# A change to a kernel

A Trainium2 kernel in raw Bass. Each change is traced through the code before it is run; then its result is given, and at the end why.

## The inputs

From the reference program:

~~~python
D_MODEL = 1024
BATCH = 1
SEQ = 512
DEPTH = 1
DEC_BATCH = 8
DEC_SEQ = 1
PAST_LEN = 1024
PAGE_SIZE = 128
MIX_WIDTH = D_MODEL
RWKV_WIDTH = MIX_WIDTH // 2
RWKV_HEAD = 64
RWKV_HEADS = RWKV_WIDTH // RWKV_HEAD
W_LORA = 64
A_LORA = 64
G_LORA = 128
RWKV_COLS = 3 * RWKV_WIDTH + W_LORA + A_LORA + G_LORA
SWA_WIDTH = MIX_WIDTH - RWKV_WIDTH
SWA_HEAD = 64
SWA_HEADS = SWA_WIDTH // SWA_HEAD
SWA_KV_HEADS = 2
KV_WIDTH = SWA_KV_HEADS * SWA_HEAD
SWA_COLS = SWA_WIDTH + 2 * KV_WIDTH
IN_COLS = RWKV_COLS + SWA_COLS
WINDOW = 128
BLOCK = 128
ROPE_THETA = 10000.0
MEM_TOKENS = 256
X_HEADS = 4
X_HEAD = 128
X_WIDTH = X_HEADS * X_HEAD
N_GROUPS = 4
EXPERTS_PER_GROUP = 8
TOP_K = 2
EXPERT_HIDDEN = 128
NORM_EPS = 1e-5
GN_EPS = 64e-5
L2_EPS = 1e-12
kernel_name = 'hymba_rwkv7_swa_sink_hmoe_step'
F32 = jnp.float32
~~~

The reference program's inputs, by name, type and shape:

~~~text
x_prompt: float32 [1, 512, 1024]
x_sample: float32 [8, 1, 1024]
mem_prompt: float32 [1, 256, 1024]
state_rwkv_shift: float32 [1, 8, 1792]
state_rwkv_wkv: float32 [1, 8, 8, 64, 64]
cache_swa_k: float32 [1, 8, 128, 2, 64]
cache_swa_v: float32 [1, 8, 128, 2, 64]
cache_mem_k: float32 [1, 8, 256, 4, 128]
cache_mem_v: float32 [1, 8, 256, 4, 128]
norm_mix: float32 [1, 1024]
w_in: float32 [1, 1024, 2560]
mu_shift: float32 [1, 1792]
w_decay0: float32 [1, 512]
w_decay_up: float32 [1, 64, 512]
a0: float32 [1, 512]
w_a_up: float32 [1, 64, 512]
w_g_up: float32 [1, 128, 512]
k_k: float32 [1, 512]
k_a: float32 [1, 512]
r_k: float32 [1, 8, 64]
ln_x_w: float32 [1, 512]
ln_x_b: float32 [1, 512]
attn_sink: float32 [1, 8]
w_out: float32 [1, 1024, 1024]
norm_cross: float32 [1, 1024]
norm_mem: float32 [1, 1024]
w_cq: float32 [1, 1024, 512]
w_ck: float32 [1, 1024, 512]
w_cv: float32 [1, 1024, 512]
w_co: float32 [1, 512, 1024]
norm_ffn: float32 [1, 1024]
w_group_router: float32 [1, 1024, 4]
b_group_router: float32 [1, 4]
w_expert_router: float32 [1, 1024, 32]
b_expert_router: float32 [1, 32]
w_exp_gate: float32 [1, 4, 8, 1024, 128]
w_exp_up: float32 [1, 4, 8, 1024, 128]
w_exp_down: float32 [1, 4, 8, 128, 1024]
norm_final: float32 [1024]
~~~

## The kernel

This version passes the check below. Parts that the changes do not touch are left out, as marked.

~~~python
from contextlib import ExitStack
import numpy as np
import concourse.bass as bass
from concourse import mybir
F32 = mybir.dt.float32
I32 = mybir.dt.int32
U32 = mybir.dt.uint32
ALU = mybir.AluOpType
ACT = mybir.ActivationFunctionType
X = mybir.AxisListType.X
P = 128
D = 1024
KD = D // P
SEQ = 512
NS = 8
NT = SEQ + NS
HALF = NT // 2
TILES = SEQ // P
H = 8
HD = 64
PAIRS = H // 2
CH = 64
# ... lines 23 to 32 left out
NEG = -1e30
NE = 32
FH = 128
PAIRS_E = 2 * NT
BS = 64
BSHIFT = BS.bit_length() - 1
OVER = (PAIRS_E - 1) // BS
NBLK = NE + OVER
COUNT = max(NBLK, BS)
# ... lines 42 to 77 left out
Q_COLS = (slice(0, 256), slice(256, NT))
# ... lines 79 to 81 left out
CROSS_ORDER = (
    ("q", 0, 1), ("ot", 1), ("q", 1, 1), ("q", 2, 1), ("q", 3, 1),
    ("qrow", 0), ("xs", 0), ("q", 0, 0), ("xs", 1), ("xn", 0), ("qb", 0), ("q", 1, 0), ("xt", 0), ("xn", 1), ("qb", 1),
# ... lines 85 to 92 stand in the diff
def projected_rows():
    g = []
    for n, t in enumerate(OUT_ORDER):
# ... lines 96 to 99 left out
def bank_plan():
# ... lines 101 to 103 left out
    for what, n in FRONT_ORDER:
# ... lines 105 to 125 left out
    for what, t, n in RECUR_ORDER:
# ... lines 127 to 133 left out
        else:
            g += {"tok": [(("tok", t, i), "a") for i in range(3)],
                  "AB": [(("AB", t, n, e), "v") for e in range(2)],
# ... lines 137 to 143 stand in the diff
                  "Y": [(("Y", t, u), "a") for u in range(2)],
                  "sample": [],
# ... lines 146 to 169 left out
    for what, n, *half in CROSS_ORDER:
        g += {"q": [(("q", n, *half), "a")],
# ... lines 172 to 176 left out
              "cq": [],
              "qrow": [(("qrow",), "a")],
              "qb": [(("qb", n), "v")],
              "wc": [(("wc", n, i), "v") for i in range(0 if n < TILES else 1, 2)],
# ... lines 181 to 186 stand in the diff
              "coT": [(("coT", i), "v") for i in (0, 1)]}[what]
    g += [(("ranks",), "v"), (("slots",), "v")]
    return g
def small_kernel(nc, A, O):
    plan = bank_plan()
    place = {key: n for n, (key, _) in enumerate(plan)}
# ... lines 193 to 202 left out
    with ExitStack() as ctx:
        def sem(name):
            return ctx.enter_context(nc.semaphore(name))
        arena = ctx.enter_context(nc.sbuf_tensor("arena", [P, 53166], F32))
# ... lines 207 to 219 left out
        sel = region("sel", 5 * P).rearrange("p (a t) -> p a t", a=5)
# ... lines 221 to 225 left out
        small = region("small", 64)
# ... lines 227 to 240 left out
        PR = region("PR", RW * (NT + 1)).rearrange("p (j n) -> p j n", j=RW)
# ... lines 242 to 281 left out
        akv = ring[2][:, 1536:2048]
        Gt = ring[2][:, 2048:2560]
        WT = ring[2][:, 2560:3072].rearrange("p (c t) -> p c t", c=4)
        Ut = ring[2][:, 3072:3584]
        yT = hB
        SS = arena[:, at["hB"] + 2080:at["hB"] + 2080 + 2048].rearrange("p (i j) -> p i j", i=32)
        Stmp = ring[0][:, 0:2048].rearrange("p (i j) -> p i j", i=32)
        sv = ring[0][:, 3072:3072 + 5 * HD].rearrange("p (a j) -> p a j", a=5)
# ... lines 290 to 332 left out
        iota = misc[:, 0:COUNT]
        pair_no1 = misc[:, COUNT:COUNT + 10]
        valid = misc[:, COUNT + 10:COUNT + 15]
# ... lines 336 to 363 left out
        off = [0]
        def route_region(n, dt=None):
            v = hBf[:, off[0]:off[0] + n]
            off[0] += n
            return v if dt is None else v.bitcast(dt)
        T5 = TILES + 1
        J = 2 * T5
        cw = [route_region(T5) for _ in range(2)]
        eid = route_region(OVER + 1)
        eidI = route_region(OVER + 1, I32)
        pid = route_region(NBLK)
        pidI = route_region(NBLK, I32)
        tokI = route_region(NBLK, I32)
        tokP = route_region(PAIRED, I32)
        halfI = route_region(NBLK, I32)
        idg = [route_region(1, I32)[0:BS]]
        ids = [route_region(1, I32)]
        scrap = route_region(5)
# ... lines 382 to 409 stand in the diff
        pair_d = nc.dram_tensor("pair_d", (PAIRS_E, D), F32, kind="Internal").ap()
        half_rows = pair_d.rearrange("n (h d) -> (n h) d", h=2)
        ys_d = nc.dram_tensor("ys_d", (NS, 512), F32, kind="Internal").ap()
        full = sem("psum_full")
        evac = {"v": sem("emptied_by_vector"), "a": sem("emptied_by_scalar")}
# ... lines 415 to 446 left out
        s_bv = sem("bonus_applied")
        s_st = sem("state_ready")
# ... lines 449 to 454 stand in the diff
        s_rs = sem("y_deviations_inverted")
        s_fin = sem("y_final")
# ... lines 457 to 479 left out
        s_mk = sem("choices_ready")
        s_exp1 = sem("router_exponents_ready")
        s_exp2 = sem("router_exponentials_done")
# ... lines 483 to 488 stand in the diff
        s_free = sem("beyond_block_may_start")
        s_ow = sem("beyond_weights_loaded")
# ... lines 491 to 513 left out
        def reuse(pe, key):
            n = place[key]
            if n >= BANKS:
                for e, k in rank[plan[n - BANKS][0]]:
                    pe.wait_ge(evac[e], k)
            return bank(key)
        def filled(eng, key):
            eng.wait_ge(full, place[key] + 1)
            return bank(key)
        def done(eng, key, by="av"):
            for e, k in rank[key]:
                if e in by:
                    eng.wait_ge(evac[e], k)
# ... lines 527 to 548 left out
        for key, s, _, _ in loads:
# ... lines 550 to 559 left out
        def _(sp):
# ... lines 561 to 563 left out
            def load_first(i):
                key, s, src, k = loads[i]
                sp.dma_start(weights(key, k), src).then_inc(s_w[s], 16)
# ... lines 567 to 572 left out
            _, s, src, k = loads[0]
            sp.dma_start(weights(("w_in", 3))[:, :, 0:2 * P], src[:, :, 0:2 * P]).then_inc(s_wfirst, 16)
            sp.dma_start(weights(("w_in", 3))[:, :, 2 * P:], src[:, :, 2 * P:]).then_inc(s_w[s], 16)
            sp.dma_start(srow[0:NS, :], A["state_rwkv_shift"][0]).then_inc(s_par, 16)
            r = 0
            for name, n in PAR_ROWS:
                src = A[name][0]
                if name == "r_k":
                    src = src.rearrange("h d -> (h d)")
                sp.dma_start(prow[r:r + n, :], src.rearrange("(r c) -> r c", c=P)).then_inc(s_par, 16)
# ... lines 583 to 593 left out
            sp.dma_start(sinks[:, 0:H], bass.AP(row.tensor, row.offset, [[0, P], [1, H]])).then_inc(s_sink, 16)
            sp.dma_start(sinks[0:64, H:H + 1], bass.AP(row.tensor, row.offset, [[0, NS], [1, H], [1, 1]])) \
                .then_inc(s_sink, 16)
            for i in range(3, n_early):
                key, s, src, k = loads[i]
                prev = [l[0] for l in loads[:i] if l[1] == s][-1]
                sp.wait_ge(full, place[last_use[prev]] + 1)
                sp.dma_start(weights(key, k), src).then_inc(s_w[s], 16)
# ... lines 602 to 616 left out
            for a in range(5):
                src = vec_d[a].rearrange("b (h j) -> (b h) j", j=HD)
                src = bass.AP(src.tensor, src.offset, [[HD, NS * H], [0, 2], [1, HD]])
                sp.dma_start(sv[:, a, :], src).then_inc(s_svl, 16)
# ... lines 621 to 624 left out
            sp.wait_ge(s_ss, 8)
            sp.dma_start(O["sample_wkv"][0].rearrange("b h (u i) j -> (b h u) (i j)", u=2),
                         SS.rearrange("p i j -> p (i j)")).then_inc(s_sso, 16)
            sp.wait_ge(s_ss, 9)
# ... lines 629 to 649 left out
            def load_projection(i):
                key, s, src, k = loads[i]
                sp.dma_start(weights(key, k), src).then_inc(s_w[s], 16)
# ... lines 653 to 657 left out
            sp.dma_start(O["prompt_wkv"][0, 0].rearrange("h i j -> i h j"),
                         wkvO.rearrange("i (h j) -> i h j", h=H)).then_inc(s_wkvo, 16)
# ... lines 660 to 667 left out
            def memory_load(kv, b, dst, signal):
                src = A[f"cache_mem_{kv}"][0, b]
                sp.dma_start(dst, src.rearrange("(a p) h d -> p a (h d)", p=P)).then_inc(signal, 16)
# ... lines 671 to 678 left out
            for i in range(n_early + 2, n_early + 4):
                key, s, src, k = loads[i]
                if key == ("w_co",):
                    sp.wait_ge(full, place[("wo", OUT_ORDER[-1], 1)] + 1)
                sp.dma_start(weights(key, k), src).then_inc(s_w[s], 16)
# ... lines 684 to 700 left out
            sp.wait_ge(full, place[("wc", 1, 1)] + 1)
# ... lines 702 to 722 left out
            with sp.If(beyond > 0):
# ... lines 724 to 728 left out
                sp.wait_ge(s_free, OVER + 1)
# ... lines 730 to 740 left out
            sp.wait_ge(s_out, 16 * (2 + T5))
        @block.gpsimd
        def _(pool):
# ... lines 744 to 768 left out
            parts = [slice(i, i + 4) for i in range(0, 32, 4)]
            def along(i):
                return sv[:, i, :].unsqueeze(1).to_broadcast([P, 4, HD])
            def across(a, p):
                return a[:, p].unsqueeze(2).to_broadcast([P, 4, HD])
            for p in parts:
                tt(Stmp[:, p, :], SS[:, p, :], along(0), ALU.mult).then_inc(s_sa, 1)
            for p in parts:
                tt(SS[:, p, :], SS[:, p, :], along(3), ALU.mult).then_inc(s_pch, 1)
            pool.wait_ge(s_ssa, 1)
            pool.wait_ge(s_st, 4)
            for p in parts:
                tt(Stmp[:, p, :], along(1), across(ssa, p), ALU.mult).then_inc(s_pch, 1)
            for n, p in enumerate(parts):
                pool.wait_ge(s_pch, 9 + n)
                tt(SS[:, p, :], SS[:, p, :], Stmp[:, p, :], ALU.add).then_inc(s_pch, 1)
            for n, p in enumerate(parts):
                pool.wait_ge(s_pch, 17 + n)
                tt(Stmp[:, p, :], along(2), across(svv, p), ALU.mult).then_inc(s_pch, 1)
# ... lines 788 to 794 stand in the diff
                pool.wait_ge(sem, value)
                return pool.tensor_tensor(scrap[:, cell:cell + 1], scrap[:, 1:2], scrap[:, 1:2], ALU.add)
# ... lines 797 to 799 left out
            def scatter(src, rows, signal):
                pool.indirect_dma_start(half_rows, bass.IndirectOffsetOnAxis(rows.bitcast(U32), 0), src, None,
                                        bounds_check=2 * PAIRS_E - 1, oob_is_err=False).then_inc(signal, 16)
            def gather_pair(p):
                gather(xg[p % NXG], tokP[:, p:p + 1], s_gx[p % NXG])
            for p in range(NXG):
# ... lines 806 to 811 stand in the diff
                    pool.wait_ge(s_pX, 2 * p + 2)
                    gather_pair(p + NXG)
                pool.wait_ge(s_ay, b + 1)
                scatter(yb[b % NB3], halfI[:, b:b + 1], s_ys[b % NB3])
            pool.wait_ge(s_ys[0], 16 * (NE // NB3))
            pool.wait_ge(s_pX, NE)
            beyond = pool.value_load(eidI[0:1, OVER:OVER + 1], min_val=0, max_val=OVER)
            with pool.If(beyond > 0):
# ... lines 820 to 826 stand in the diff
                    gather(xg[0][0:BS], idg[0], s_ogx)
                    carried(s_oA, n * 3 + 3, 3)
# ... lines 829 to 833 left out
        def _(pe):
            last = [None]
            def mm(out, lhsT, rhs, start=True, stop=True):
                last[0] = pe.matmul(out, lhsT, rhs, start=start, stop=stop, skip_group_check=True)
# ... lines 838 to 840 left out
            def close():
                last[0].then_inc(full, 1)
# ... lines 843 to 931 left out
            def by_token(t, _):
                for i, src in enumerate((B0, B1, PR[:, 4:8, :])):
                    o = reuse(pe, ("tok", t, i))
                    off = 1 if i == 2 else 0
# ... lines 936 to 938 left out
            def turned_by_token():
                pe.wait_ge(s_prep, 4)
                pe.wait_ge(s_mix, 14)
                for i in range(6):
                    o = reuse(pe, ("svec", i))
                    for c in range(4):
                        src = (B0[:, c, SEQ:NT], B1[:, c, SEQ:NT], PR[:, 4 + c, 1 + SEQ:1 + NT], wS[:, c, :],
# ... lines 946 to 1008 left out
            def by_chunk(o, lhs, rhs, hs):
                for n, h in enumerate(hs):
                    for u in range(2):
                        rows = slice(CH * u, CH * u + CH)
                        mm(o[rows, n * CH:(n + 1) * CH], lhs(h)[rows, :], rhs(h)[rows, :])
                close()
            def level(t, k):
# ... lines 1016 to 1036 left out
                def X(h):
# ... lines 1038 to 1059 left out
            def final(h):
                return Xi[:, h, :] if h < 4 else Xj[1][:, h - 4, :]
            def last_products(t, _):
                done(pe, ("tokV", t))
                by_chunk(reuse(pe, ("akv", t)), lambda h: ABs[t % 2][:, h, 3, :],
                         lambda h: tokV[:, t, h * HD:(h + 1) * HD], range(H))
# ... lines 1066 to 1068 left out
                o = [reuse(pe, ("WT", t, u)) for u in range(2)]
                for c in range(4):
                    for u in range(2):
                        rows = slice(CH * u, CH * u + CH)
                        for e in range(2):
                            h = 2 * c + e
                            mm(o[u][64 * e:64 * e + 64, c * CH:(c + 1) * CH], tokXs[0][0][rows, h * HD:(h + 1) * HD],
                               final(h)[rows, :])
# ... lines 1077 to 1083 stand in the diff
                if n == 0:
                    pe.wait_ge(s_vz, 1)
                elif u == 0:
# ... lines 1087 to 1090 left out
                for c in range(4):
                    for e in range(2):
                        b = 64 * e
                        mm(o[e][tk:tk + 64, c * HD:(c + 1) * HD], WT[b:b + 64, c, tk:tk + 64], ST[b:b + 64, n, c, :])
                        if c == 3:
                            close()
            def state(t, u):
                tk = 64 * u
# ... lines 1099 to 1108 left out
            def outputs_begun(t, _):
                done(pe, ("U", t, 1, 1))
                o = [reuse(pe, ("Y", t, u)) for u in range(2)]
                for c in range(4):
                    for lhs, a in ((tokV[:, t, :], 2), (Ut, 0)):
                        for u in range(2):
                            rows = slice(CH * u, CH * u + CH)
                            for e in range(2):
                                h, to = 2 * c + e, 64 * (e ^ u)
# ... lines 1118 to 1121 left out
            def outputs(t, _):
# ... lines 1123 to 1125 left out
                for c in range(4):
                    for e in range(2):
                        for u in range(2):
                            b, to = 64 * e, 64 * (e ^ u)
# ... lines 1130 to 1200 left out
            def head_variances(t, _):
# ... lines 1202 to 1204 left out
                for c in range(4):
                    src = ysq[:, c, :] if t < TILES else ysqS[:, c, :]
# ... lines 1207 to 1457 left out
            pe.wait_ge(s_mk, 1)
# ... lines 1459 to 1507 left out
            def gate_up(b):
# ... lines 1509 to 1511 left out
                gate_up_products(bG[b % 2], xTe[p % 2][:, :, b % 2 * BS:b % 2 * BS + BS], we[b % NW]).then_inc(s_pG, 1)
# ... lines 1513 to 1554 left out
        def _(act):
            chain = [0]
            def link(ins):
                chain[0] += 1
                ins.then_inc(a_ch, 1)
                act.wait_ge(a_ch, chain[0])
            act.wait_ge(s_eps, 1)
            for t in range(TILES + 1):
# ... lines 1563 to 1566 left out
                act.activation(ms, ms, ACT.Sqrt, scale=1.0 / D, bias=small[0:R, 41:42]).then_inc(s_sq, 1)
            act.wait_ge(s_mem, 16)
            for t in range(2):
                ms = small[:, 5 + t:6 + t]
                link(act.activation(junk, memX[:, t, :], ACT.Square, accum_out=ms))
                act.activation(ms, ms, ACT.Sqrt, scale=1.0 / D, bias=small[:, 41:42]).then_inc(s_sq, 1)
# ... lines 1573 to 1576 left out
            def projected(key, o):
                _, j, s = key
# ... lines 1579 to 1648 left out
            for what, t, n in RECUR_ORDER:
# ... lines 1650 to 1690 left out
                elif what == "fin":
                    o = filled(act, ("akv", t))
                    act.copy(akv, o[:, :]).then_inc(evac["a"], 1)
# ... lines 1694 to 1724 left out
                elif what == "rstd":
                    lo, hi = GROUPS[t]
                    done(act, ("var", hi - 1))
                    act.activation(rs[:, lo:hi, :], rs[:, lo:hi, :], ACT.Sqrt, scale=1.0 / HD,
                                   bias=small[:, 40:41]).then_inc(s_dev, 1)
# ... lines 1730 to 1737 left out
            def row_norm(key, t):
# ... lines 1739 to 1742 left out
                act.activation(ms, ms, ACT.Sqrt, scale=1.0 / D, bias=small[0:R, 41:42]).then_inc(s_sq2, 1)
            def rows_written(t):
                R = tile_rows(t)
                n = NORM_ORDER.index(t)
                act.wait_ge(s_xn2, T5 + n + 1)
                act.dma_start(hn_d[t * P:t * P + R, :], xn[(T5 + n) % 2][0:R, :]).then_inc(s_hn[n % 2], 16)
            for t in OUT_ORDER:
                row_norm("wo", t)
            for what, n, *half in CROSS_ORDER:
# ... lines 1752 to 1779 left out
                elif what == "cq":
                    row_norm("wc", n)
                elif what == "ct":
                    rows_written(n)
                elif what == "csT":
                    exps(9, 32, 1, MT, False)
                elif what == "co":
# ... lines 1787 to 1795 stand in the diff
                act.wait_ge(s_pG, b + 1)
                act.activation(silu, bG[b % 2][:, 0:BS], ACT.Silu).then_inc(s_as, 1)
                act.wait_ge(s_pA, b + 1)
                act.copy(actT, bA[:, 0:BS]).then_inc(s_aa, 1)
# ... lines 1800 to 1803 left out
            beyond = act.value_load(eidI[0:1, OVER:OVER + 1], min_val=0, max_val=OVER)
            with act.If(beyond > 0):
                act.wait_ge(s_ys[0], 16 * (NE // NB3))
                with act.Fori(0, OVER) as n:
                    act.wait_ge(s_oP, n * 4 + 2)
                    act.activation(silu, bG[0][:, 0:BS], ACT.Silu).then_inc(s_oA, 1)
                    act.wait_ge(s_oP, n * 4 + 3)
                    act.copy(actT, bA[:, 0:BS]).then_inc(s_oA, 1)
# ... lines 1812 to 1816 left out
            for t in FINAL_ORDER:
# ... lines 1818 to 1827 left out
                act.activation(ms, ms, ACT.Sqrt, scale=1.0 / D, bias=small[0:R, 41:42]).then_inc(s_sq3, 1)
        @block.vector
        def _(dve):
            chain = [0]
            def link(ins):
                chain[0] += 1
                ins.then_inc(v_ch, 1)
                dve.wait_ge(v_ch, chain[0])
            tt, ts, stt = dve.tensor_tensor, dve.tensor_scalar, dve.scalar_tensor_tensor
            link(dve.memset(PR[:, :, 0:1], 0.0))
            link(dve.memset(small[:, 40:41], GN_EPS))
            dve.memset(small[:, 41:42], EPS).then_inc(s_eps, 1)
# ... lines 1840 to 1844 left out
            def memory_rows(t):
# ... lines 1846 to 1848 left out
                ts(memX[:, t, :], memX[:, t, :], ms, None, ALU.mult).then_inc(s_xn, 1)
# ... lines 1850 to 1898 left out
            def before_sums(c, mixed):
# ... lines 1900 to 1907 left out
                stt(B1[:, c, :], R_, pcol("r_k", c), K_, ALU.mult, ALU.mult).then_inc(s_rk, 1)
                link(dve.tensor_tensor_scan(cs[:, 0:SEQ], reset, sg[:, c, 0:SEQ], 0.0, ALU.mult, ALU.add))
                tt(chunked(tail[c % 2]), chunked(cs)[:, :, CH - 1:CH].to_broadcast([P, NCH, CH]), chunked(cs),
                   ALU.subtract).then_inc(s_cs, 1)
# ... lines 1912 to 1935 left out
            for what, n in FRONT_ORDER:
# ... lines 1937 to 1960 left out
                elif what == "turn":
                    dve.reciprocal(small[:, 8:40].rearrange("p (c n) -> p c n", c=4), PC).then_inc(s_inv, 1)
# ... lines 1963 to 1968 left out
            def softmax(n, rows, heads, W, sink):
# ... lines 1970 to 1976 left out
                ts(neg, mx, -1.0, None, ALU.mult).then_inc(s_max, 1)
            def normalise(n, rows, heads, W, sink):
# ... lines 1979 to 1988 left out
                tt(sm, sm, sums.unsqueeze(2).to_broadcast([rows, heads, W]), ALU.mult).then_inc(s_prob, 1)
            def window_tile(t):
# ... lines 1991 to 1993 left out
                for e in range(2):
                    for i in range(2):
                        o = filled(dve, ("s", t, e, i))
                        stt(sm[:, 4 * i + e:4 * i + e + 3:2, 0:W], o[:, 0:2 * W].rearrange("p (n s) -> p n s", n=2),
                            HD ** -0.5, band, ALU.mult, ALU.add).then_inc(evac["v"], 1)
            def sample_softmax():
# ... lines 2000 to 2003 left out
                ts(rows[:, 8:9], rows[:, 0:1], -1.0, None, ALU.mult).then_inc(s_smax, 1)
            def sample_normalise():
# ... lines 2006 to 2009 left out
                ts(sampleW[0:64, :], sampleW[0:64, :], rows[:, 16:17], None, ALU.mult).then_inc(s_sprob, 1)
            def y_final(g):
# ... lines 2012 to 2021 left out
                for c in range(4):
                    ins = stt(yT[:, c, lo:hi], yT[:, c, lo:hi], pcol("ln_x_b", c), PR[:, 8 + c, 1 + lo:1 + hi],
# ... lines 2024 to 2027 left out
            for what, t, n in RECUR_ORDER:
                hs = slice(n * HALF, (n + 1) * HALF)
                if what == "sample" and n == 0:
# ... lines 2031 to 2038 stand in the diff
                    tt(ropeT, o[:, 0:HALF], sinT[:, hs], ALU.mult).then_inc(evac["v"], 1)
                    link(tt(SQ[:, t, hs], SQ[:, t, hs], cosT[:, hs], ALU.mult))
# ... lines 2041 to 2049 left out
                elif what == "vk":
                    dve.memset(small[:, 43:44], 0.0).then_inc(s_rope, 1)
# ... lines 2052 to 2062 left out
                elif what == "AB":
# ... lines 2064 to 2069 left out
                    for e in range(2):
                        o = filled(dve, ("AB", t, n, e))
                        tt(ABs[t % 2][:, 4 * n + e:4 * n + e + 3:2, :, :],
                           o[:, :].rearrange("p (h a t) -> p h a t", h=2, a=4),
                           chunk_mask.unsqueeze(1).to_broadcast([P, 2, 4, CH]), ALU.mult).then_inc(evac["v"], 1)
                elif what == "N0":
                    for e in range(2):
                        o = filled(dve, ("N0", t, e))
                        tt(N0s[t][:, e:H:2, :], o[:, 0:256].rearrange("p (h t) -> p h t", h=4),
                           below.unsqueeze(1).to_broadcast([P, 4, CH]), ALU.mult).then_inc(evac["v"], 1)
# ... lines 2080 to 2086 stand in the diff
                    for u in range(2):
                        rows, other = slice(CH * u, CH * u + CH), slice(CH * (1 - u), CH * (1 - u) + CH)
                        ins = tt(Xi[other, 4:8, :], ABs[t % 2][rows, 4:8, 1, :], idb[rows], ALU.add)
                    ins.then_inc(s_st, 1)
                    dve.wait_ge(s_st, 2 * t + 2)
                elif what == "level":
                    xs = [x_half(n, q) if n < 4 else slice(0, 256) for q in range(2)]
# ... lines 2094 to 2106 left out
                        added(1)
                        added(0)
                    elif n > 3:
# ... lines 2110 to 2118 stand in the diff
                        done(dve, ("S", m // 2 if m % 2 else m // 2 - 1, (m + 1) % 2))
                    link(tt(ST[:, m + 1, :, :], ST[:, m, :, :],
# ... lines 2121 to 2128 stand in the diff
                    m = 2 * t + n
                    o = filled(dve, ("S", t, n))
                    tt(ST[:, m + 1, :, :], ST[:, m + 1, :, :], o[:, 0:256].rearrange("p (c i) -> p c i", c=4),
# ... lines 2132 to 2136 left out
                elif what == "mean":
                    R = tile_rows(t)
                    o = filled(dve, ("mean", t))
                    ts_ = slice(t * P, t * P + R)
# ... lines 2141 to 2158 left out
                elif what == "ssT":
                    o = filled(dve, ("ssT",))
                    ts(sampleW[0:64, :], o[0:64, 0:P], HD ** -0.5, None, ALU.mult).then_inc(evac["v"], 1)
# ... lines 2162 to 2190 left out
            def normed(n, t):
# ... lines 2192 to 2195 left out
                if n >= T5 + 2:
                    dve.wait_ge(s_hn[(n - T5) % 2], 16 * ((n - T5) // 2))
                ts(xn[n % 2][0:R, :], x[0:R, t, :], ms, None, ALU.mult).then_inc(s_xn2, 1)
            def gained(hkey, t, gi):
                R = tile_rows(t)
                for i in range(2):
                    o = filled(dve, (hkey, t, i))
                    g = gains[:, gi, 4 * i:4 * i + 4].unsqueeze(2).to_broadcast([P, 4, R])
# ... lines 2204 to 2206 left out
            for n, t in enumerate(OUT_ORDER):
# ... lines 2208 to 2211 left out
            def route_evicted(t):
                R = tile_rows(t)
# ... lines 2214 to 2219 stand in the diff
                    stat = stats[(5 + n) % 2]
                    for i in range(2):
                        o = filled(dve, ("xs", n, i))
                        link(dve.tensor_reduce(stat[:, 2 * i:2 * i + 2], o[:, :].rearrange("p (n s) -> p n s", n=2), X,
                                               ALU.max))
                    ts(stat[:, 8:8 + XH], stat[:, 0:XH], -(P ** -0.5), None, ALU.mult).then_inc(s_max, 1)
                elif what == "xn":
                    normalise(5 + n, P, XH, MT, None)
                elif what == "qb":
                    o = filled(dve, ("qb", n))
                    dve.wait_ge(s_kvr[n], 16)
                    tt(prods[n % 2], cache_of(n), o[:, :].unsqueeze(1).to_broadcast([P, 2, 512]), ALU.mult) \
                        .then_inc(evac["v"], 1)
                    done(dve, ("qb", n))
                    dve.tensor_reduce(csS[:, :, 4 * n:4 * n + 4],
                                      prods[n % 2].rearrange("p a (h d) -> p a h d", h=XH), X, ALU.add) \
# ... lines 2236 to 2238 left out
                elif what == "wc":
                    residual("wc", n)
                elif what == "cn":
                    normed(T5 + NORM_ORDER.index(n), n)
                elif what == "ct":
# ... lines 2244 to 2249 stand in the diff
                    done(dve, ("csT",))
                    softmax(9, 32, 1, MT, None)
                elif what == "cpT":
                    normalise(9, 32, 1, MT, None)
                    o = filled(dve, ("cpT",))
                    dve.tensor_copy(cpS, o[:, 0:64].rearrange("p (a n) -> p a n", a=2)).then_inc(evac["v"], 1)
                elif what == "coT":
                    for i in (0, 1):
                        o = filled(dve, ("coT", i))
                        for h in range(XH):
# ... lines 2260 to 2297 stand in the diff
            cnt_e = RC[:, T5 * NE:]
            link(ts(nb, cnt_e, float(BS - 1), None, ALU.add))
            link(dve.tensor_copy(nbI, nb))
            link(ts(nbI, nbI, BSHIFT, None, ALU.arith_shift_right))
            link(dve.tensor_copy(nb, nbI))
            link(ts(nb, nb, -1.0, 0.0, ALU.add, ALU.max))
            link(dve.tensor_tensor_scan(cum, zer, nb, 0.0, ALU.mult, ALU.add))
            link(tt(nb, cum, nb, ALU.subtract))
            link(stt(nb, nb, float(NE - 1), iota[:, 0:NE], ALU.add, ALU.subtract))
            rk = RC[:, 0:T5 * NE].rearrange("p (t e) -> p t e", t=T5)
            link(ts(far, rk, float(BS), None, ALU.is_ge))
# ... lines 2309 to 2312 left out
            for j in range(2):
# ... lines 2314 to 2316 left out
                link(tt(sj, sj, mi, ALU.add))
            link(dve.tensor_copy(slot_blockI, slot))
            link(ts(slot_blockI, slot_blockI, BSHIFT, None, ALU.arith_shift_right))
            link(dve.tensor_copy(slot_block, slot_blockI))
            link(stt(slot, slot_block, float(-BS), slot, ALU.mult, ALU.add))
            for j in range(J):
                ts(in_block[:, j, :], iota[:, 0:NBLK], slot_block[:, j:j + 1], None, ALU.is_equal)
                ts(in_row[:, j, :], iota[:, 0:BS], slot[:, j:j + 1], pair_no1[:, j:j + 1], ALU.is_equal, ALU.mult) \
                    .then_inc(s_slot, 1)
            o = filled(dve, ("slots",))
            link(ts(none, o[:, 0:NBLK], 0.5, 1e6, ALU.is_lt, ALU.mult))
# ... lines 2328 to 2338 stand in the diff
            link(ts(m1, ee, 1.0, None, ALU.add))
            link(dve.reciprocal(m1, m1))
            link(tt(cw[0], m1, psel, ALU.mult))
            link(tt(cw[1], cw[0], ee, ALU.mult))
            link(tt(big, cum.unsqueeze(1).to_broadcast([P, OVER, NE]),
                    iota[:, 0:OVER].unsqueeze(2).to_broadcast([P, OVER, NE]), ALU.is_le))
            link(dve.tensor_reduce(eid[:, 0:OVER], big, X, ALU.add))
            link(ts(eid[:, 0:OVER], eid[:, 0:OVER], float(NE - 1), None, ALU.min))
            link(dve.tensor_copy(eid[:, OVER:OVER + 1], cum[:, NE - 1:NE]))
# ... lines 2348 to 2360 left out
            for b in range(NE):
                dve.wait_ge(s_as, b + 1)
                tt(act_e, silu, bG[b % 2][:, BS:2 * BS], ALU.mult).then_inc(s_vm, 1)
# ... lines 2364 to 2366 left out
            ts(diag[1], ident, cw[1][:, 0:1], None, ALU.mult).then_inc(s_diag, 1)
            beyond = dve.value_load(eidI[0:1, OVER:OVER + 1], min_val=0, max_val=OVER)
            with dve.If(beyond > 0):
                dve.wait_ge(s_ys[0], 16 * (NE // NB3))
                with dve.Fori(0, OVER) as n:
# ... lines 2372 to 2374 left out
                    tt(act_e, silu, bG[0][:, BS:2 * BS], ALU.mult).then_inc(s_oV, 1)
# ... lines 2376 to 2383 left out
            def final_rows(t):
# ... lines 2385 to 2388 left out
                stt(x[0:R, t, :], x[0:R, t, :], ms, gfin[0:R, :], ALU.mult, ALU.mult).then_inc(s_res, 1)
# ... lines 2390 to 2409 left out
def tables():
# ... lines 2411 to 2432 left out
    parts = [ident, bones, strict, incl, strict, incl, band, tri, swap, dup[0], dup[1], dsw[0], dsw[1], cos, sin, misc]
    return np.concatenate(parts, axis=1).astype(np.float32)
def kernel(**inputs):
# ... lines 2436 to 2439 left out
    for name in _INS:
        a = np.ascontiguousarray(inputs[name])
        arrays[f"in_{name}"] = a
        A[name] = nc.dram_tensor(f"in_{name}", a.shape, mybir.dt.from_np(a.dtype), kind="ExternalInput").ap()
    c = tables()
    arrays["in_tables"] = c
    A["c_tables"] = nc.dram_tensor("in_tables", c.shape, F32, kind="ExternalInput").ap()
# ... lines 2447 to 2451 left out
~~~

## The check

Each version is built for the chip and then run in the instruction-level simulator with its race detector on. The run must end, and the outputs must be finite and agree with the reference within bounds. A version can fail by a data race, a semaphore race, a deadlock, NaN or inf, wrong values, a read of memory that it has not written, or a refusal by the build. The simulator fills memory that was never written with NaN and refuses most reads of bytes that still belong to an earlier tile.

## Change 1, to the kernel above

~~~diff
--- before.py
+++ after.py
@@ -85,8 +85,8 @@
     ("xo", 0), ("q", 2, 0), ("xt", 1), ("qb", 2), ("xo", 1), ("q", 3, 0), ("xs", 2), ("qb", 3), ("xs", 3), ("xn", 2),
     ("wc", 2), ("xn", 3), ("xt", 2), ("qb", 4), ("xo", 2), ("xt", 3), ("qb", 5), ("xo", 3), ("qb", 6), ("cq", 2),
     ("cn", 2), ("wc", 3), ("qb", 7), ("ct", 2), ("cq", 3), ("cn", 3), ("wc", 0), ("csT", 0), ("ct", 3), ("rt", 2),
-    ("rt", 3), ("cpT", 0), ("cq", 0), ("cn", 0), ("co", 0), ("ct", 0), ("rt", 0), ("coT", 0), ("wc", 4), ("cq", 4),
-    ("wc", 1), ("cn", 4), ("ct", 4), ("rt", 4), ("cq", 1), ("cn", 1), ("ct", 1), ("rt", 1))
+    ("rt", 3), ("cpT", 0), ("cq", 0), ("cn", 0), ("co", 0), ("sel", 2), ("ct", 0), ("rt", 0), ("coT", 0), ("wc", 4), ("cq", 4),
+    ("sel", 0), ("wc", 1), ("cn", 4), ("ct", 4), ("rt", 4), ("cq", 1), ("cn", 1), ("ct", 1), ("rt", 1), ("sel", 1))
 FINAL_ORDER = (4, 1, 0, 2, 3)
 def tile_rows(t):
     return P if t < TILES else NS
@@ -137,7 +137,7 @@
                   "X0": [],
                   "wm": [],
                   "N0": [(("N0", t, e), "v") for e in range(2)],
-                  "fin": [(("akv", t), "a"), (("WT", t, 0), "a"), (("WT", t, 1), "a"), (("G", t), "v")],
+                  "fin": [(("akv", t), "a"), (("WT", t, 0), "a"), (("WT", t, 1), "a")] + [(("G", t, e), "v") for e in range(2)],
                   "U": [(("U", t, n, 0), "v"), (("U", t, n, 1), "v")],
                   "S": [(("S", t, n), "v")],
                   "Ya": [],
@@ -181,6 +181,7 @@
               "cn": [],
               "ct": [(("xT3", n, i), "v") for i in range(2)],
               "rt": [(("route", n), "v")],
+              "sel": [],
               "csT": [(("csT",), "v")],
               "cpT": [(("cpT",), "v")],
               "co": [(("co", i), "a") for i in (0, 1)],
@@ -382,28 +383,33 @@
         assert off[0] <= 1088
         Lg = arena[:, at["saved"]:at["saved"] + T5 * 36].rearrange("p (t n) -> p t n", t=T5)
         assert at["shiftS"] == at["saved"] + RW * 9 and T5 * 36 <= RW * (9 + NS)
+        off[0] = 4 * NT
         Tg = route_region(T5 * 4).rearrange("p (t n) -> p t n", t=T5)
         Le = route_region(T5 * NE).rearrange("p (t n) -> p t n", t=T5)
-        Ta = route_region(T5 * NE).rearrange("p (t n) -> p t n", t=T5)
         oh = [route_region(T5 * NE).rearrange("p (t n) -> p t n", t=T5) for _ in range(2)]
         ohg = route_region(T5 * 4).rearrange("p (t n) -> p t n", t=T5)
         Mk = route_region(T5 * NE).rearrange("p (t n) -> p t n", t=T5)
-        RC = route_region(6 * NE)
         Sc = route_region(6 * NE).rearrange("p (t n) -> p t n", t=6)
-        slot_all = route_region(T5 * NE).rearrange("p (t n) -> p t n", t=T5)
         gmx, psel, m1, m2, mi, ee = [route_region(T5) for _ in range(6)]
+        zer = route_region(NE)
+        onesm = route_region(P)
         slot = route_region(J)
         slot_block = route_region(J)
         slot_blockI = route_region(J, I32)
         in_block = route_region(J * NBLK).rearrange("p (j b) -> p j b", j=J)
-        in_row = route_region(J * BS).rearrange("p (j r) -> p j r", j=J)
-        nb, cum, zer = [route_region(NE) for _ in range(3)]
-        big = route_region(OVER * NE).rearrange("p (b e) -> p b e", b=OVER)
-        far = route_region(T5 * NE).rearrange("p (t n) -> p t n", t=T5)
+        nb, cum = [route_region(NE) for _ in range(2)]
         nbI = route_region(NE, I32)
         none = route_region(NBLK)
-        onesm = route_region(P)
-        assert off[0] <= KD * NT
+        assert off[0] <= KD * NT, off[0]
+        off[0] = 1088
+        RC = route_region(6 * NE)
+        slot_all = route_region(T5 * NE).rearrange("p (t n) -> p t n", t=T5)
+        far = route_region(T5 * NE).rearrange("p (t n) -> p t n", t=T5)
+        in_row = route_region(J * BS)
+        Ta = in_row[:, 0:T5 * NE].rearrange("p (t n) -> p t n", t=T5)
+        big = in_row[:, 0:OVER * NE].rearrange("p (b e) -> p b e", b=OVER)
+        in_row = in_row.rearrange("p (j r) -> p j r", j=J)
+        assert off[0] <= 4 * NT + T5 * 4 + T5 * NE, off[0]
         banks = [ctx.enter_context(nc.psum_tensor(f"bank{i}", [P, 512], F32)) for i in range(BANKS)]
         vec_d = nc.dram_tensor("vec_d", (6, NS, 512), F32, kind="Internal").ap()
         hn_d = nc.dram_tensor("hn_d", (NT, D), F32, kind="Internal").ap()
@@ -449,6 +455,7 @@
         s_svd = sem("sample_vectors_out")
         s_svl = sem("sample_vectors_in")
         s_ss = sem("sample_states_done")
+        s_sr = sem("sample_state_receptance_ready")
         s_ysl = sem("sample_outputs_in")
         s_ysq = sem("y_squared")
         s_dev = sem("y_deviations_ready")
@@ -483,6 +490,7 @@
         s_slot = sem("slots_ready")
         s_eid = sem("expert_ids_ready")
         s_idx = sem("row_indices_ready")
+        s_half = sem("half_row_indices_ready")
         s_wgu = [sem(f"gate_up_loaded{i}") for i in range(NW)]
         s_wd = [sem(f"down_loaded{i}") for i in range(NW)]
         s_osc = sem("beyond_rows_scattered")
@@ -788,7 +796,10 @@
             for n, p in enumerate(parts):
                 pool.wait_ge(s_pch, 25 + n)
                 tt(SS[:, p, :], SS[:, p, :], Stmp[:, p, :], ALU.add).then_inc(s_ss, 1)
-            pool.wait_ge(s_idx, 1)
+            for n, p in enumerate(parts):
+                pool.wait_ge(s_ss, 1 + n)
+                tt(Stmp[:, p, :], SS[:, p, :], along(4), ALU.mult).then_inc(s_sr, 1)
+            pool.wait_ge(s_idx, 2)
             for i in range(2):
                 pool.wait_ge(s_hn[i], 16 * (3 - i))
             def carried(sem, value, cell=0):
@@ -806,6 +817,7 @@
                 gather_pair(p)
             pool.wait_ge(s_pX, 2)
             gather_pair(NXG)
+            pool.wait_ge(s_half, 1)
             for b in range(NE):
                 p = b // 2 + 1
                 if b % 2 == 0 and p + NXG < PAIRED:
@@ -820,7 +832,7 @@
                 pool.memset(scrap, 0.0).then_inc(s_free, 1)
                 with pool.Fori(0, OVER) as n:
                     pool.wait_ge(s_free, n + 1)
-                    pool.wait_ge(s_idx, 1)
+                    pool.wait_ge(s_half, 1)
                     pool.tensor_copy(idg[0], tokI[0:BS, bass.ds(n + NE, 1)]).then_inc(s_idc, 1)
                     pool.tensor_copy(ids[0], halfI[:, bass.ds(n + NE, 1)]).then_inc(s_idc, 1)
                     carried(s_idc, n * 2 + 2)
@@ -1077,7 +1089,15 @@
                         if c == 3:
                             close()
                 done(pe, ("akv", t))
-                by_chunk(reuse(pe, ("G", t)), final, lambda h: akv[:, h * HD:(h + 1) * HD], range(H))
+                o = [reuse(pe, ("G", t, e)) for e in range(2)]
+                for c in range(4):
+                    for u in range(2):
+                        for e in range(2):
+                            h, rows, to = 2 * c + e, slice(CH * u, CH * u + CH), CH * (u ^ e)
+                            mm(o[e][to:to + CH, c * HD:(c + 1) * HD], final(h)[rows, :],
+                               akv[rows, h * HD:(h + 1) * HD])
+                            if c == 3 and u == 1:
+                                close()
             def updates(t, u):
                 tk, n = 64 * u, 2 * t + u
                 done(pe, ("WT", t, 1))
@@ -1787,9 +1807,9 @@
                     for i in (0, 1):
                         o = filled(act, ("co", i))
                         act.copy(coS[i], o[:, :]).then_inc(evac["a"], 1)
-            act.wait_ge(s_exp1, 1)
+            act.wait_ge(s_exp1, 5)
             act.activation(Tg, Tg, ACT.Exp).then_inc(s_exp2, 1)
-            act.wait_ge(s_exp1, 2)
+            act.wait_ge(s_exp1, 6)
             act.activation(ee, ee, ACT.Exp).then_inc(s_exp2, 1)
             bG, bA, bY = [banks[2], banks[6]], banks[3], [banks[4], banks[5]]
             for b in range(NE):
@@ -2031,8 +2051,7 @@
                     dve.wait_ge(s_sa, 8)
                     dve.tensor_reduce(ssa, Stmp, X, ALU.add).then_inc(s_ssa, 1)
                 elif what == "sample":
-                    dve.wait_ge(s_ss, 8)
-                    link(tt(Stmp, SS, sv[:, 4, :].unsqueeze(1).to_broadcast([P, 32, HD]), ALU.mult))
+                    dve.wait_ge(s_sr, 8)
                     dve.tensor_reduce(sy, Stmp, X, ALU.add).then_inc(s_ss, 1)
                 elif what == "rq":
                     o = filled(dve, ("rq", t, n))
@@ -2080,7 +2099,7 @@
                 elif what == "X0":
                     done(dve, ("AB", t, 1, 1))
                     if t > 0:
-                        done(dve, ("G", t - 1))
+                        done(dve, ("G", t - 1, 1))
                         done(dve, ("WT", t - 1, 1))
                     idb = chunk_ident.unsqueeze(1).to_broadcast([P, 4, CH])
                     tt(Xi[:, 0:4, :], ABs[t % 2][:, 0:4, 1, :], idb, ALU.add).then_inc(s_st, 1)
@@ -2110,9 +2129,11 @@
                         added(0)
                         added(1)
                 elif what == "fin":
-                    o = filled(dve, ("G", t))
-                    dve.tensor_copy(Gt, o[:, :]).then_inc(evac["v"], 1)
-                    done(dve, ("G", t))
+                    for e in range(2):
+                        o = filled(dve, ("G", t, e))
+                        dve.tensor_copy(Gt.rearrange("p (c e i) -> p c e i", e=2, i=HD)[:, :, e, :],
+                                        o[:, 0:256].rearrange("p (c i) -> p c i", c=4)).then_inc(evac["v"], 1)
+                    done(dve, ("G", t, 1))
                 elif what == "U":
                     tk, m = 64 * n, 2 * t + n
                     if m > 0:
@@ -2121,8 +2142,8 @@
                             PC[:, :, m:m + 1].to_broadcast([P, 4, HD]), ALU.mult))
                     for e in range(2):
                         o = filled(dve, ("U", t, n, e))
-                        of = [a[tk:tk + 64, :].rearrange("p (c e i) -> p c e i", e=2, i=HD)[:, :, e, :]
-                              for a in (Ut, Gt)]
+                        of = [a[b:b + 64, :].rearrange("p (c e i) -> p c e i", e=2, i=HD)[:, :, e, :]
+                              for a, b in ((Ut, tk), (Gt, tk ^ (64 * e)))]
                         tt(of[0], o[tk:tk + 64, 0:256].rearrange("p (c i) -> p c i", c=4), of[1], ALU.add) \
                             .then_inc(evac["v"], 1)
                 elif what == "S":
@@ -2214,6 +2235,29 @@
                 o = filled(dve, ("route", t))
                 dve.wait_ge(s_rw, 16 * 4)
                 tt(Lg[0:R, t, :], o[0:R, 0:36], rbias[0:R, :], ALU.add).then_inc(evac["v"], 1)
+            def choices(ts, k):
+                def wide(a, n):
+                    return a[:, ts].unsqueeze(2).to_broadcast([P, k, n])
+                def first_max(src, n, top, out):
+                    io = iota[:, 0:n].unsqueeze(1).to_broadcast([P, k, n])
+                    link(dve.tensor_reduce(top[:, ts], src, X, ALU.max))
+                    link(tt(out, src, wide(top, n), ALU.is_lt))
+                    link(stt(out, out, 100.0, io, ALU.mult, ALU.add))
+                    link(dve.tensor_reduce(mi[:, ts], out, X, ALU.min))
+                    link(tt(out, io, wide(mi, n), ALU.is_equal))
+                lg, le = Lg[:, ts, 0:4], Lg[:, ts, 4:36]
+                first_max(lg, 4, gmx, ohg[:, ts])
+                tt(Tg[:, ts], lg, wide(gmx, 4), ALU.subtract).then_inc(s_exp1, 1)
+                link(dve.tensor_scalar(ohg[:, ts], ohg[:, ts], -NEG, NEG, ALU.mult, ALU.add))
+                link(tt(Le[:, ts].rearrange("p t (g e) -> p t g e", g=4), le.rearrange("p t (g e) -> p t g e", g=4),
+                        ohg[:, ts].unsqueeze(3).to_broadcast([P, k, 4, 8]), ALU.add))
+                first_max(Le[:, ts], NE, m1, oh[0][:, ts])
+                link(stt(Le[:, ts], oh[0][:, ts], NEG, Le[:, ts], ALU.mult, ALU.add))
+                first_max(Le[:, ts], NE, m2, oh[1][:, ts])
+                tt(ee[:, ts], m2[:, ts], m1[:, ts], ALU.subtract).then_inc(s_exp1, 1)
+                for j in range(2):
+                    link(tt(oh[j][:, ts], oh[j][:, ts], wide(valid, NE), ALU.mult))
+                link(tt(Mk[:, ts], oh[0][:, ts], oh[1][:, ts], ALU.add))
             link(dve.memset(Lg, 0.0))
             for what, n, *_ in CROSS_ORDER:
                 if what == "xs":
@@ -2244,6 +2288,23 @@
                     gained("xT3", n, 3)
                 elif what == "rt":
                     route_evicted(n)
+                elif what == "sel" and n == 2:
+                    dve.memset(onesm, 1.0)
+                    dve.memset(Sc[:, 2, :], 0.0)
+                    link(dve.memset(zer, 1.0))
+                    done(dve, ("route", 3))
+                    choices(slice(2, 4), 2)
+                    link(dve.tensor_copy(Sc[:, 3, :], Mk[:, 2, :]))
+                    link(tt(Sc[:, 0, :], Mk[:, 2, :], Mk[:, 3, :], ALU.add))
+                elif what == "sel" and n == 0:
+                    done(dve, ("route", 0))
+                    choices(slice(0, 1), 1)
+                    link(tt(Sc[:, 1, :], Sc[:, 0, :], Mk[:, 0, :], ALU.add))
+                elif what == "sel":
+                    done(dve, ("route", 1))
+                    choices(slice(1, 5, 3), 2)
+                    link(tt(Sc[:, 4, :], Sc[:, 1, :], Mk[:, 1, :], ALU.add))
+                    tt(Sc[:, 5, :], Sc[:, 4, :], Mk[:, 4, :], ALU.add).then_inc(s_mk, 1)
                 elif what == "csT":
                     o = filled(dve, ("csT",))
                     ts(Sm[1][0:32, 0:MT], o[0:32, 0:MT], P ** -0.5, None, ALU.mult).then_inc(evac["v"], 1)
@@ -2260,38 +2321,8 @@
                             lo = h * P + 16 * i + h
                             ins = dve.tensor_copy(yT[:, h, SEQ + 4 * i:SEQ + 4 * i + 4], o[:, lo:lo + 109:36])
                         ins.then_inc(evac["v"], 1)
-            dve.memset(onesm, 1.0)
-            dve.memset(Sc[:, 0, :], 0.0)
-            link(dve.memset(zer, 1.0))
-            done(dve, ("route", 1))
             def wide(a, n):
                 return a.unsqueeze(2).to_broadcast([P, T5, n])
-            def first_max(src, n, top, out):
-                io = iota[:, 0:n].unsqueeze(1).to_broadcast([P, T5, n])
-                link(dve.tensor_reduce(top, src, X, ALU.max))
-                link(tt(out, src, wide(top, n), ALU.is_lt))
-                link(stt(out, out, 100.0, io, ALU.mult, ALU.add))
-                link(dve.tensor_reduce(mi, out, X, ALU.min))
-                link(tt(out, io, wide(mi, n), ALU.is_equal))
-            lg, le = Lg[:, :, 0:4], Lg[:, :, 4:36]
-            first_max(lg, 4, gmx, ohg)
-            tt(Tg, lg, wide(gmx, 4), ALU.subtract).then_inc(s_exp1, 1)
-            link(ts(ohg, ohg, -NEG, NEG, ALU.mult, ALU.add))
-            for t in range(T5):
-                tt(Le[:, t, :].rearrange("p (g e) -> p g e", g=4), le[:, t, :].rearrange("p (g e) -> p g e", g=4),
-                   ohg[:, t, :].unsqueeze(2).to_broadcast([P, 4, 8]), ALU.add)
-            link(dve.memset(small[:, 44:45], 0.0))
-            first_max(Le, NE, m1, oh[0])
-            link(stt(Le, oh[0], NEG, Le, ALU.mult, ALU.add))
-            first_max(Le, NE, m2, oh[1])
-            tt(ee, m2, m1, ALU.subtract).then_inc(s_exp1, 1)
-            for j in range(2):
-                link(tt(oh[j], oh[j], wide(valid, NE), ALU.mult))
-            link(tt(Mk, oh[0], oh[1], ALU.add))
-            link(dve.tensor_copy(Sc[:, 1, :], Mk[:, 0, :]))
-            for t in range(1, T5 - 1):
-                link(tt(Sc[:, t + 1, :], Sc[:, t, :], Mk[:, t, :], ALU.add))
-            tt(Sc[:, T5, :], Sc[:, T5 - 1, :], Mk[:, T5 - 1, :], ALU.add).then_inc(s_mk, 1)
             o = filled(dve, ("ranks",))
             dve.tensor_copy(RC, o[:, 0:6 * NE]).then_inc(evac["v"], 1)
             done(dve, ("ranks",))
@@ -2328,11 +2359,11 @@
             stt(pid, o[:, 0:NBLK], -1.0, none, ALU.add, ALU.add).then_inc(evac["v"], 1)
             done(dve, ("slots",))
             link(dve.tensor_copy(pidI, pid))
-            ts(tokP[0:BS, :], pidI[0:BS, 0:NE:2], 1, None, ALU.arith_shift_right)
-            ts(tokP[BS:P, :], pidI[BS:P, 1:NE:2], 1, None, ALU.arith_shift_right)
+            ts(tokP[0:BS, :], pidI[0:BS, 0:NE:2], 1, None, ALU.arith_shift_right).then_inc(s_idx, 1)
+            ts(tokP[BS:P, :], pidI[BS:P, 1:NE:2], 1, None, ALU.arith_shift_right).then_inc(s_idx, 1)
             link(ts(tokI, pidI, 1, None, ALU.arith_shift_right))
             link(ts(pid, pid, 2.0, upper, ALU.mult, ALU.add))
-            dve.tensor_copy(halfI, pid).then_inc(s_idx, 1)
+            dve.tensor_copy(halfI, pid).then_inc(s_half, 1)
             dve.wait_ge(s_exp2, 2)
             link(dve.tensor_reduce(psel, Tg, X, ALU.add))
             link(dve.reciprocal(psel, psel))
~~~

### Trace

1. The diff in order.
- CROSS_ORDER gains ("sel", 2), ("sel", 0), ("sel", 1).
- The bank plan splits ("G", t) into ("G", t, 0) and ("G", t, 1), and gives "sel" no bank.
- The layout of route regions in hBf changes: one run from 4 * NT, a second from 1088, with Ta and big as views of in_row.
- Semaphores s_sr and s_half are new.
- Pool multiplies the state by along(4), then waits s_idx 2, and later s_half 1.
- PE writes G into two banks.
- ACT waits s_exp1 5 and 6.
- DVE changes: sample, X0, fin, U, choices with the three sel branches, and s_idx/s_half.

2. G. For chunk u and parity e, PE writes o[e] at partitions 64 * (u ^ e), reading rows 64u of final(h) and akv. Each bank gets row tile 0 and row tile 1 in different halves: e=0 gives u=0 to 0 and u=1 to 64; e=1 gives the reverse. So no quadrant of a bank is shared by both row tiles. The Trainium skill's PSUM page reports the collision for one bank and quadrant. Closes fall at c=3, u=1, e=0 then e=1, which is two closes for two plan entries. The DVE copies read 256 columns of each, and four heads of 64 fill them. U with n=1, e=1 takes Gt at 64 ^ 64 = 0, where chunk 1 of odd heads was put; n=0, e=1 takes 64. Its inputs are one PSUM and one SBUF operand, so the two-SBUF-input quadrant rule does not apply. Values agree. The four extra plan entries shift later banks; RECUR_ORDER is left out, so the distances between Ya and Y cannot be counted.

3. Sample state on Pool. Can the new product overwrite Stmp before the add has read it? Part n waits s_ss 1 + n, which is the increment of the add on that part, so both the SS write and the Stmp read are complete. The ninth s_ss increment comes from DVE after s_sr 8, so it cannot satisfy an earlier wait. DVE reduces Stmp after all eight s_sr. Row 4 of sv was read before through the Pool chain with no other wait printed in that branch, and its load shares s_svl with the other four. The SP store of SS overlaps only reads. This closes.

4. Row indices. The two tokP writes each raise s_idx, and gather_pair reads both halves after 2. The halfI copy raises s_half after a linked tokI. Pool scatters after s_half 1, and the beyond loop waits for it too. These reads are covered.

5. choices. T5 = 5. The slices are 2:4 (tiles 2, 3), 0:1 (tile 0) and 1:5:3 (tiles 1, 4), so every tile is chosen once. Route evictions for 2 and 3 precede ("sel", 2), route 0 precedes ("sel", 0), and routes 4 and 1 precede ("sel", 1). The s_exp1 values are Tg 1, ee 2, Tg 3, ee 4, Tg 5, ee 6, so ACT's waits at 5 and 6 mean all Tg and all ee. The name ts is shadowed, but choices calls dve.tensor_scalar explicitly. The Le add has three free dimensions, as the AB multiply has.

6. Prefix sums. Sc[2] = 0, Sc[3] = M2, Sc[0] = M2+M3, Sc[1] adds M0, Sc[4] adds M1, Sc[5] adds M4. That is a consistent permuted order 2, 3, 0, 1, 4 with the total in Sc[5]. Ranks remain unique. s_mk follows the last add, and onesm and Sc[2] come earlier on the same engine. This closes.

7. Early region. NT = 520, so 4 * NT = 2080. Cross output yT[:, h] for h up to 3 ends at 2080, so Tg and later regions start just above it. The destination inside `gained` is left out, so a clash with the upper half of hB cannot be settled.

8. Addresses, in fp32 columns of hBf. Tg: 5 * 4 = 20, so 2080 to 2100. Le: 160, so 2100 to 2260. Then from 1088: RC 192 gives 1088 to 1280; slot_all 160 gives up to 1440; far 160 up to 1600; in_row J * BS = 10 * 64 = 640 gives 1600 to 2240. The assertion `off[0] <= 4 * NT + T5 * 4 + T5 * NE` is 2240 <= 2260 and passes. It therefore permits in_row to lie over Tg and most of Le. Ta ends at 1760. big is 16 * 32 = 512, so it ends at 2112 and also covers Tg.

9. Are Tg and Le dead when in_row is written? Le is last read by the second and third first_max in choices, before s_mk, on DVE itself; it is dead. Tg is not. The write is `ts(in_row[:, j, :], iota[:, 0:BS], slot[:, j:j + 1], ...)` for j = 0 to 9. Row j=0 covers 1600 to 1664, j=6 covers 1984 to 2048, j=7 covers 2048 to 2112, j=9 covers 2176 to 2240. Row j=7, positions 32 to 51, is exactly Tg.

10. Who else touches Tg? ACT runs `act.activation(Tg, Tg, ACT.Exp).then_inc(s_exp2, 1)` after s_exp1 5: a read and a write of 2080 to 2100. DVE waits for it only at `dve.wait_ge(s_exp2, 2)`, after the slots bank is evicted and halfI is written. The j=7 write is earlier, before `filled(dve, ("slots",))`. Could another wait order them? DVE waits in between for `full` at ranks, which PE raises after s_mk, a DVE signal. ACT's next printed signals after the exponentials are s_as and s_aa, behind s_pG, and the experts depend on the slots. No printed signal leads from the Exp to the in_row write. The two accesses to these 20 columns are unordered.

11. The values are wrong as well on any schedule. After the wait, `tensor_reduce(psel, Tg, X, ALU.add)` reads columns that j=7 has filled with zero or a pair number, unless the Exp lands later and turns those into exponentials. Either way the softmax denominator is lost; all-zero groups give reciprocal infinity. The big write itself comes after psel is formed, so it adds no second damage.

12. Ranking. The G split, Pool product, index semaphores and prefix order hold in the printed lines. The overlay of in_row on live Tg does not. The access met first is DVE's j=7 write against ACT's in-place Exp, and the race detector sees it before psel is read. The forecast is a data race in SBUF, with inf or wrong weights behind it if the run were to continue.

Verdict before the run: it fails with a data race (chance of passing: 4 in 100).

### Result

The version failed with a data race.

~~~text
RaceCondition: Single-core race (core 0)
WRITE(arena) without proper synchronization with prior op WRITE(arena) which is Activation instruction #370, but this WRITE is only synchronized with Activation instructions through #368.
Prior Instruction I-6229 : ACT Activation wait:S[router_exponents_ready]>=5 out=[dt.float32@arena_set+12750:[[53166, 128], [1, 20]]] in=[dt.float32@arena_set+12750:[[53166, 128], [1, 20]], 0, 1, 0] func=ActivationFunctionType.Exp  update:S[router_exponentials_done]++1
Current Instruction I-7847 : DVE TensorScalarPtr out=[dt.float32@arena_set+12718:[[53166, 128], [1, 64]]] in=[dt.float32@arena_set+2832:[[53166, 128], [1, 64]], dt.float32@arena_set+13819:[[53166, 128], [1, 1]], dt.float32@arena_set+2903:[[53166, 128], [1, 1]]] op0=AluOpType.is_equal reverse0=False op1=AluOpType.mult reverse1=False apply_transpose=False is_tensor_scalar_addr=False is_scalar_tensor_tensor=False is_tensor_tensor_scan=False negate_second_output=False  update:S[slots_ready]++1
~~~

## Trying a fix

Steps 8 to 10 found this fault. With `hBf` at column 10670, ACT's in-place Exp covers 12750 to 12770, which is `Tg`. DVE's write starts at 12718, column 2048, row j=7 of `in_row`. A repair must keep `Tg` off that overlay; only dead `Le` may lie under it.

~~~diff
--- before.py
+++ after.py
@@ -385,6 +385,6 @@
         assert at["shiftS"] == at["saved"] + RW * 9 and T5 * 36 <= RW * (9 + NS)
         off[0] = 4 * NT
+        Le = route_region(T5 * NE).rearrange("p (t n) -> p t n", t=T5)
         Tg = route_region(T5 * 4).rearrange("p (t n) -> p t n", t=T5)
-        Le = route_region(T5 * NE).rearrange("p (t n) -> p t n", t=T5)
         oh = [route_region(T5 * NE).rearrange("p (t n) -> p t n", t=T5) for _ in range(2)]
         ohg = route_region(T5 * 4).rearrange("p (t n) -> p t n", t=T5)
@@ -410,5 +410,5 @@
         big = in_row[:, 0:OVER * NE].rearrange("p (b e) -> p b e", b=OVER)
         in_row = in_row.rearrange("p (j r) -> p j r", j=J)
-        assert off[0] <= 4 * NT + T5 * 4 + T5 * NE, off[0]
+        assert off[0] <= 4 * NT + T5 * NE, off[0]
         banks = [ctx.enter_context(nc.psum_tensor(f"bank{i}", [P, 512], F32)) for i in range(BANKS)]
         vec_d = nc.dram_tensor("vec_d", (6, NS, 512), F32, kind="Internal").ap()
~~~

`Le` takes 2080 to 2240 and `Tg` 2240 to 2260. `in_row` ends at 2240, so the tightened assertion passes with equality, and `big` ends at 2112. Every later region keeps its address. DVE's last read of `Le` precedes `s_mk` and the first `in_row` write. The total and all counts stay the same. The remaining risk is a fault hidden after the slots, in the earlier gathers or in left-out lines; a pass is expected. Chance of passing: 91 in 100.

The patched version passed the check.

The run confirms that the race is gone and that the outputs agree in the simulator; the patched version was not run on a chip. Swapping `Tg` and `Le` cures the fault by giving the Exp and the `in_row` write separate bytes. It adds no wait and gives up no part of the change. The tighter assertion was not tested alone: it would not cure the race. The try says that a repair must keep `Tg` off the overlay. That is stricter than the rule: DVE could instead wait for `s_exp2` at 2 and form `psel` before the first `in_row` write. That repair was not run.

## Why change 1 failed

The rule, from the message: a write needs ordering after another engine's earlier write of the same bytes. No wait stands between ACT's Exp and the `in_row` write, so only separate bytes could keep them apart. Before the change, `Tg` and `in_row` were separate `route_region` allocations in one run.

A chip would be harmed too (not run): the Trainium skill's architecture page says that engines run independently and that unsynced access to the same memory is a real hazard. Even with the Exp finished first, `psel` would sum `in_row` data.

The trace in hindsight. The forecast was right, and steps 8 to 10 decided it.

Step 11 is false in "Either way the softmax denominator is lost". An Exp that reads `Tg` before the row write and writes after it leaves the exponentials intact; what it spoils is `in_row`, which the slot products may then read.

Steps 2 and 7 left open what rested on left-out lines: the bank distances and the destination in `gained`. The patched version keeps the G split, Pool product, index semaphores and permuted prefix order, and its pass settles those for the simulator only.

To carry over. When a relayout lets one buffer lie over others, list every engine that still reads or writes each covered buffer and find what orders each of those accesses before the new write. An assertion on the end offset shows which buffers are covered, not that they are dead.
